# A change to a kernel

A Trainium2 kernel in raw Bass. Each change is traced through the code before it is run; then its result is given, and at the end why.

## The inputs

From the reference program:

~~~python
D_MODEL = 1024
BATCH = 1
SEQ = 1024
DEPTH = 1
DEC_BATCH = 8
DEC_SEQ = 1
PAST_LEN = 2048
PAGE_SIZE = 128
HEAD_DIM = 64
NSA_HEADS = 8
NSA_GROUPS = 2
HPG = NSA_HEADS // NSA_GROUPS
ROT_DIM = HEAD_DIM // 4
ROPE_THETA = 500000.0
CMP_BLK = 32
CMP_STRIDE = 16
CMP_HID = HEAD_DIM
SLC_BLK = 64
N_SEL = 16
WINDOW = 512
Q_BLK = 128
HG_HEADS = 4
HG_FDIM = 128
HG_IDIM = 128
HG_CHUNK = 64
D_FF = 2816
CONV_W = 3
EPS = 1e-6
NEG = -1e30
NSA_WIDTH = NSA_HEADS * HEAD_DIM
KV_WIDTH = NSA_GROUPS * HEAD_DIM
HG_FWIDTH = HG_HEADS * HG_FDIM
HG_IWIDTH = HG_HEADS * HG_IDIM
IN_SPLITS = (NSA_WIDTH, KV_WIDTH, KV_WIDTH, KV_WIDTH, KV_WIDTH, KV_WIDTH, KV_WIDTH, 3 * NSA_HEADS,
             HG_FWIDTH, HG_FWIDTH, HG_IWIDTH, HG_IWIDTH, D_MODEL, D_MODEL)
N_IN = sum(IN_SPLITS)
kernel_name = 'nsa_hgrn2_gated_hybrid_step'
~~~

The reference program's inputs, by name, type and shape:

~~~text
x_prompt: float32 [1, 1024, 1024]
x_sample: float32 [8, 1, 1024]
cache_cmp_k: float32 [1, 160, 128, 2, 64]
cache_cmp_v: float32 [1, 160, 128, 2, 64]
cache_slc_k: float32 [1, 160, 128, 2, 64]
cache_slc_v: float32 [1, 160, 128, 2, 64]
cache_win_k: float32 [1, 8, 512, 2, 64]
cache_win_v: float32 [1, 8, 512, 2, 64]
state_hgrn: float32 [1, 8, 4, 128, 128]
state_ffn_conv: float32 [1, 8, 2, 2816]
page_table: int32 [8, 16]
c_prompt: float32 [1, 1024]
c_sample: float32 [8, 1024]
ada_w: float32 [1, 1024, 6144]
ada_b: float32 [1, 6144]
norm_attn: float32 [1, 1024]
norm_ffn: float32 [1, 1024]
w_in: float32 [1, 1024, 5400]
q_gain: float32 [1, 64]
k_gain: float32 [1, 3, 64]
cmp_w1: float32 [1, 2, 2048, 64]
cmp_w2: float32 [1, 2, 64, 64]
cmp_pe: float32 [1, 2, 32, 64]
hg_lb: float32 [2, 512]
hg_norm: float32 [1, 128]
w_br_nsa: float32 [1, 512, 1024]
w_br_hg: float32 [1, 512, 1024]
w_out: float32 [1, 1024, 1024]
w_up: float32 [1, 1024, 5632]
conv_w: float32 [1, 3, 2816]
conv_b: float32 [1, 2816]
w_down: float32 [1, 2816, 1024]
~~~

## The kernel

This version passes the check below. Parts that the changes do not touch are left out, as marked.

~~~python
import math
import numpy as np
import concourse.bass as bass
import concourse.mybir as mybir
F32 = mybir.dt.float32
F32R = mybir.dt.float32r
BF16 = mybir.dt.bfloat16
I32 = mybir.dt.int32
U32 = mybir.dt.uint32
U8 = mybir.dt.uint8
ALU = mybir.AluOpType
ACT = mybir.ActivationFunctionType
AX = mybir.AxisListType
P = 128
D = 1024
KT = D // P
SEQ = 1024
NB = 8
TOK = SEQ + NB
TT = SEQ // P
CH = TOK // 3
HD = 64
NH = 8
NG = 2
HPG = NH // NG
# ... lines 26 to 36 left out
NS_S = PAST // SLC + 1
WIN = 512
HGH = 4
DFF = 2816
FT = DFF // P
# ... lines 42 to 47 left out
SH1, SC1, G1, SH2, SC2, G2 = (KT * i for i in range(6))
class Core:
    pass
class Unit:
    def __init__(self, kind, t, h, lo, n, last):
        self.kind, self.t, self.h, self.lo, self.n, self.last = kind, t, h, lo, n, last
def rows_of(t):
    return P if t < TT else NB
class Chain:
    def __init__(self, sem):
        self.sem, self.base, self.n, self.per = sem, 0, 0, None
    def link(self, eng, ins):
        self.n += 1
        ins.then_inc(self.sem, 1)
        eng.wait_ge(self.sem, self.base + self.n)
    def enter(self, i, per):
        self.before = self.base + self.n
# ... lines 65 to 71 left out
    add = np.zeros((P, 2, P), np.float32)
# ... lines 73 to 106 left out
def allocate(nc):
# ... lines 108 to 120 left out
    s.xT, s.xT_r = view(x, 0, KT, TOK), x_short(0, KT, TOK)
    s.hT = sb("hT", [P, KT, TOK], F32R)
    s.ring, s.ring_short = region("ring", 8192)
    s.work, s.work_short = region("work", 25904)
    s.ident = sb("ident", [P, P], F32)
    s.identb = sb("identb", [P, P], BF16)
    s.ones = sb("ones", [P, P], F32)
    s.add = sb("add", [P, 2, P], BF16)
# ... lines 129 to 132 left out
    s.mod = sb("mod", [P, 6 * KT, NB + 1], F32)
    s.A1 = sb("A1", [P, KT, NB + 1], F32)
    s.A2 = sb("A2", [P, KT, NB + 1], F32)
    s.cT = sb("cT", [P, KT, NB + 1], F32)
    s.eps = sb("eps", [P, 1], F32)
    s.gidx = sb("gidx", [P, NB], U32)
    s.psall = nc.alloc_psum_tensor("psall", [P, 8 * 512], F32)
    s.ps = [s.psall[:, 512 * i:512 * (i + 1)] for i in range(8)]
    s.stage_sems = []
    def sem(name):
        s.stage_sems.append(nc.alloc_semaphore(name))
        return s.stage_sems[-1]
    s.sem = sem
    s.dve_chain = Chain(nc.alloc_semaphore("dve_chain"))
    s.act_chain = Chain(nc.alloc_semaphore("act_chain"))
    s.pool_chain = Chain(nc.alloc_semaphore("pool_chain"))
# ... lines 149 to 159 left out
def wait(eng, sem, value):
    if not isinstance(value, int) or value > 0:
        eng.wait_ge(sem, value)
# ... lines 163 to 166 left out
def view(t, start, *shape):
    n = 1
    for x in shape:
        n *= x
    v = t[:, start:start + n]
    if len(shape) == 1:
        return v
    names = "abcd"[:len(shape)]
# ... lines 175 to 181 stand in the diff
    c_tm = view(s.work, 9472, D)
    add_f = view(s.work, 10496, 2, P)
    panel = [view(s.ring, 2048 * i, KT, 256) for i in range(4)]
    x_in, c_in = s.sem("m_x_in"), s.sem("m_c_in")
    loaded = [s.sem(f"m_loaded{i}") for i in range(4)]
    panel_used, tr_done = s.sem("m_panel_used"), s.sem("m_tr_done")
    evac_v, evac_a, ada_done = s.sem("m_evac_v"), s.sem("m_evac_a"), s.sem("m_ada_done")
    ready = s.sem("m_cT_ready")
    ada = T["ada_w"].rearrange("(k p) n -> p k n", p=P)
    NGRP = 2 * (TT + 1)
    PANELS = G1 * P // 256
    s.spilled = s.sem("m_spilled")
    with nc.Block() as block:
        @block.sync
        def _(sp):
            sp.dma_start(s.ident[:, :], T["c_ident"]).then_inc(c_in, 16)
            sp.dma_start(c_tm[0:1, :], T["c_prompt"]).then_inc(c_in, 16)
            sp.dma_start(c_tm[1:NB + 1, :], T["c_sample"]).then_inc(c_in, 16)
            for n in range(PANELS):
                wait(sp, panel_used, n - 3)
                sp.dma_start(panel[n % 4], ada[:, :, n * 256:(n + 1) * 256]).then_inc(loaded[n % 4], 16)
            sp.wait_ge(evac_v, 3 + TT + 1)
            sp.wait_ge(evac_a, TT + 1)
            sp.dma_start(T["x_spill"], s.xT[:, :, :]).then_inc(s.spilled, 16)
        @block.scalar
        def _(act):
# ... lines 208 to 218 left out
            act.dma_start(s.rope[0:NB, TT, :], T["c_rope"][SEQ:TOK]).then_inc(x_in, 16)
            act.dma_start(s.gain[:, 0, :], T["q_gain"].partition_broadcast(P).rearrange("p a d -> p (a d)")).then_inc(x_in, 16)
            act.dma_start(s.gain[:, 1:4, :], T["k_gain"][0].partition_broadcast(P)).then_inc(x_in, 16)
            for g in range(1, NGRP, 2):
                t, half = g // 2, g % 2
                n = rows_of(t)
                act.wait_ge(tr_done, 4 + g)
# ... lines 226 to 237 stand in the diff
            for g in range(NGRP):
                t, half = g // 2, g % 2
                n = rows_of(t)
                if g < 2:
                    pe.wait_ge(evac_v, 3)
                elif g >= 4:
                    if g % 2:
                        pe.wait_ge(evac_a, (g - 4) // 2 + 1)
                    else:
                        pe.wait_ge(evac_v, 3 + (g - 4) // 2 + 1)
                for j in range(4):
                    k = 4 * half + j
# ... lines 250 to 264 stand in the diff
        def _(v):
            ch = s.dve_chain
            v.memset(s.ones[:, :], 1.0)
            ch.link(v, v.memset(s.eps[:, :], EPS))
            v.wait_ge(tr_done, 1)
            v.tensor_copy(s.cT[:, :, :], view(s.ps[1], 0, KT, 9)).then_inc(ready, 1)
# ... lines 271 to 275 left out
            v.tensor_copy(s.vec[:, 0:73], s.ps[2][:, 0:73]).then_inc(evac_v, 1)
            v.tensor_copy(s.conv[:, :, :], view(s.ps[3], 0, 4, FT)).then_inc(evac_v, 1)
            v.wait_ge(evac_v, 2)
            v.nop().then_inc(evac_v, 1)
            for g in range(0, NGRP, 2):
# ... lines 281 to 283 left out
                v.tensor_copy(s.xT[:, 4 * half:4 * half + 4, t * P:t * P + n],
                              view(s.ps[2 + g % 4], 0, 4, P)[:, :, 0:n]).then_inc(evac_v, 1)
            v.wait_ge(ada_done, 1)
            finish_modulation(s, v, 0, G1, s.ps[0])
            scale_gain(s, v, s.A1, SC1, 48)
def finish_modulation(s, v, first, end, ps):
    n = end - first
    s.dve_chain.link(v, v.tensor_tensor(s.mod[:, first:end, :], view(ps, 0, n, 9),
                                        bc(s.vec[:, first:end].unsqueeze(2), (P, n, 9)), ALU.add))
def scale_gain(s, v, A, scale, gain):
# ... lines 294 to 375 stand in the diff
        home, short = (s.ring, s.work), (s.ring_short, s.work_short)
        self.raw = [view(home[g % 2], 4096, KT, w) for g, (_, w) in enumerate(self.groups)]
        self.hi, self.lo = ([short[g % 2](at, KT, w) for g, (_, w) in enumerate(self.groups)] for at in (0, 4096))
        self.loaded = [s.sem(f"t_w{i}") for i in range(4)]
        self.w_in = T["w_in"][0].rearrange("(k p) n -> p k n", p=P)
    def load(self, eng, g):
        c, w = self.groups[g]
        eng.dma_start(self.raw[g], self.w_in[:, :, c:c + w]).then_inc(self.loaded[g], 16)
# ... lines 384 to 390 stand in the diff
    F = 21576
    sq = [view(s.work, F + 512 * i, 512) for i in range(2)]
# ... lines 393 to 400 left out
    squared, summed, rstd_ready = s.sem("t_squared"), s.sem("t_summed"), s.sem("t_rstd")
# ... lines 402 to 405 left out
    with nc.Block() as block:
        @block.gpsimd
        def _(pool):
# ... lines 409 to 420 stand in the diff
                st = kn[u % 2]
                sp.wait_ge(normed, u + 1)
                sp.wait_ge(copied, u + 1)
                rows = slice(t * P, t * P + P)
# ... lines 425 to 446 left out
        def _(pe):
# ... lines 448 to 464 left out
            for u in range(UNITS):
                g, t = u // NT, u % NT
                n, w = rows_of(t), groups[g][1]
                if t == 0:
                    pe.wait_ge(split, g + 1)
                if u >= n_psum:
                    pe.wait_ge(act_free, u - n_psum + 1)
# ... lines 472 to 477 stand in the diff
                turn(u - 1)
        @block.scalar
        def _(act):
            ch = s.act_chain
            def evacuate(u):
# ... lines 483 to 485 left out
                cols = slice(t * P, t * P + n)
                if g == 0:
                    src = view(s.ps[6 + u % 2], 0, HPG, P)[:, :, 0:n]
                    act.activation(s.qT[:, :, cols], src, ACT.Copy).then_inc(turn_read, 1)
# ... lines 490 to 495 stand in the diff
                ps = s.ps[u % n_psum]
                act.wait_ge(mm, u + 1)
# ... lines 498 to 504 left out
                if u >= 2:
                    act.wait_ge(summed, u - 1)
                if g == 0:
                    act.activation(sq[u % 2][0:n, :], ps[0:n, :], ACT.Square).then_inc(squared, 1)
# ... lines 509 to 518 left out
                act.wait_ge(squared, u + 1)
# ... lines 520 to 523 left out
                act.wait_ge(summed, u + 1)
                st = stat[u % 2]
                ch.link(act, act.activation(st[0:n, 8:16], st[0:n, 0:8], ACT.Ln, bias=s.eps[0:n, 0:1],
                                            scale=1.0 / HD))
                act.activation(st[0:n, 16:24], st[0:n, 8:16], ACT.Exp, scale=-0.5).then_inc(rstd_ready, 1)
        @block.vector
        def _(v):
            ch = s.dve_chain
            for i in range(2):
                ch.link(v, v.memset(stat[i], 1.0))
            ch.link(v, v.tensor_scalar(s.gain[:, 0, :], s.gain[:, 0, :], SCALE, None, ALU.mult))
            def cut_weights(g):
# ... lines 536 to 547 stand in the diff
                    cut_weights(u // NT + 1)
                g, t = u // NT, u % NT
                n = rows_of(t)
                ps, st, sqt = s.ps[u % n_psum], stat[u % 2], sq[u % 2]
# ... lines 552 to 561 left out
                v.wait_ge(squared, u + 1)
                sums = st[0:n, 0:kinds * heads].rearrange("p (k h) -> p k h", k=kinds)
                v.tensor_reduce(sums, parts(sqt), AX.X, ALU.add).then_inc(summed, 1)
                v.wait_ge(rstd_ready, u + 1)
                shape = (n, kinds, heads, HD)
                rstd = st[0:n, 16:16 + kinds * heads].rearrange("p (k h) -> p k h", k=kinds).unsqueeze(3)
# ... lines 568 to 594 left out
def stage_compress(nc, s, T):
# ... lines 596 to 612 left out
    evac_a, evac_v = s.sem("c_evac_a"), s.sem("c_evac_v")
    lift, summed, gelu, placed = s.sem("c_lift"), s.sem("c_summed"), s.sem("c_gelu"), s.sem("c_placed")
# ... lines 615 to 639 left out
        def _(sp):
            for a in range(2):
                for r in range(2):
                    sp.dma_start(w1[:, a, :, r * HD:(r + 1) * HD],
                                 T["cmp_w1"][0, a, r * 1024:(r + 1) * 1024].rearrange("(e q) h -> q e h", q=P)
                                 ).then_inc(small, 16)
                sp.dma_start(w2[0:HD, a, :], T["cmp_w2"][0, 0]).then_inc(small, 16)
            sp.dma_start(pe_rows[0:32, :], T["cmp_pe"][0].rearrange("a (r q) d -> (a r) (q d)", q=2)).then_inc(small, 16)
            sp.dma_start(w2[0:HD, 2, :], T["cmp_w2"][0, 1]).then_inc(small, 16)
            sp.dma_start(sub, T["c_sub"]).then_inc(small, 16)
            sp.dma_start(pages.bitcast(I32), T["page_rows"]).then_inc(small, 16)
            for a, src in enumerate((T["p_ck"], T["p_cv"])):
                sp.dma_start(rows[a][0:NSUB_P].rearrange("p t c -> p (t c)"),
                             src[0, 0].rearrange("(n t) g d -> n (t g d)", t=CMP_STRIDE)).then_inc(prompt_in[a], 16)
        @block.gpsimd
        def _(pool):
            pool.wait_ge(idx_ready, 1)
            for b in range(NB):
                for a, src in enumerate((T["cache_cmp_k"], T["cache_cmp_v"])):
                    pool.wait_ge(turned, 4 * (2 * b + a) + 4)
                    pool.indirect_dma_start(
                        out=rows[a].rearrange("p t c -> p (t c)"), out_offset=None,
                        in_=src[0].rearrange("n (j t) g d -> (n j) (t g d)", t=CMP_STRIDE),
                        in_offset=bass.IndirectOffsetOnAxis(ap=s.gidx[:, b:b + 1], axis=0)).then_inc(rows_in[a], 16)
# ... lines 664 to 766 left out
    part = view(s.ring, 5120, 512)
# ... lines 768 to 814 left out
        def _(sp):
            sp.dma_start(cmp_add_f, T["c_cmp_add"]).then_inc(masks_in, 16)
            sp.dma_start(cmp_mul, T["c_cmp_mul"]).then_inc(masks_in, 16)
        @block.gpsimd
        def _(pool):
            for new, old in ((T["s_wk"], T["cache_win_k"]), (T["s_wv"], T["cache_win_v"])):
                pool.dma_start(new[0, :, 0:WIN - 1].rearrange("b t g d -> b (t g d)"),
                               old[0, :, 1:WIN].rearrange("b t g d -> b (t g d)")).then_inc(window_out, 16)
            pool.wait_ge(window_out, 32)
# ... lines 824 to 1023 left out
    turned, evac_v, evac_a = s.sem("d_turned"), s.sem("d_evac_v"), s.sem("d_evac_a")
# ... lines 1025 to 1031 left out
        def _(sp):
            sp.dma_start(gate, T["gate_rows"].rearrange("b (h c) -> (b h) c", c=3)).then_inc(small, 16)
            sp.dma_start(own, T["c_own"]).then_inc(small, 16)
            sp.dma_start(over[0:NC_S], T["c_over"]).then_inc(small, 16)
            sp.dma_start(lower, T["c_lower"]).then_inc(small, 16)
            sp.wait_ge(turned, 4 * NB)
            for b in range(NB):
                sp.dma_start(win_keys[b], T["cache_win_k"][0, b].rearrange("(p t) g d -> p t (g d)", t=4)).then_inc(wk_in, 16)
            sp.wait_ge(vals_used, NB)
            for b in range(NB):
                sp.dma_start(win_vals[b], T["cache_win_v"][0, b].rearrange("(p t) g d -> p t (g d)", t=4)).then_inc(wv_in, 16)
# ... lines 1043 to 1284 left out
def stage_hgrn(nc, s, T):
    kinds = (C_HQ, C_HF, C_HG)
    w_in = T["w_in"][0].rearrange("(k p) n -> p k n", p=P)
    raw = [view(s.ring, 2048 * i + 1024, KT, P) for i in range(2)]
    w_hi, w_lo = ([s.ring_short(2048 * i + at, KT, P) for i in range(2)] for at in (0, 1024))
# ... lines 1290 to 1293 left out
    S = view(s.ring, 7168, TT, P)
# ... lines 1295 to 1301 left out
    dec, dec_d, ssq, rstd, lnv = (st[:, 24 + 8 * i:32 + 8 * i] for i in range(5))
    od, sqd, lnd, rstd_d, part = (st[:, 64 + 8 * i:72 + 8 * i] for i in range(5))
    w_loaded = [s.sem(f"g_w{i}") for i in range(2)]
    cut, split = s.sem("g_cut"), s.sem("g_split")
# ... lines 1306 to 1313 left out
    rstd_ready, o_ready, o_scaled, o_turned, o_read = (s.sem(f"g_{n}") for n in ("rstd", "o", "o_scaled", "o_turned", "o_read"))
# ... lines 1315 to 1318 left out
    with nc.Block() as block:
        @block.sync
        def _(sp):
            sp.dma_start(kdT.bitcast(I32), T["c_levels"]).then_inc(masks_in, 16)
            for h in range(HGH):
                for i, c in enumerate(kinds):
                    j = 3 * h + i
                    wait(sp, projected, 3 * (j - 1))
                    sp.dma_start(raw[j % 2], w_in[:, :, c + h * P:c + (h + 1) * P]).then_inc(w_loaded[j % 2], 16)
# ... lines 1328 to 1334 left out
            def take_low(j):
                pool.wait_ge(cut, j + 1)
                low(pool, w_lo[j % 2], raw[j % 2], w_hi[j % 2]).then_inc(split, 1)
# ... lines 1338 to 1480 left out
        def _(v):
# ... lines 1482 to 1520 left out
            def attend(h, u):
# ... lines 1522 to 1558 left out
                if u == 3:
                    v.wait_ge(updates, h + 1)
                    wait(v, states_out, 32 * h)
                    src = view(s.psall, 6 * 512, TT, P)
# ... lines 1563 to 1596 left out
def stage_mix(nc, s, T):
# ... lines 1598 to 1602 left out
    raw = [view(t, at + 2048, 2, KT, P) for t, at in base]
    w_hi, w_lo = ([short(at + o, 2, KT, P) for short, at in ((s.ring_short, 0), (s.work_short, 16512))]
                  for o in (0, 2048))
    w_br = [view(t, at + 4096, 2, 4, P) for t, at in base]
    panel = [view(s.ring, 5120 + 1024 * i, KT, P) for i in range(2)]
    sig = [view(s.work, 21632 + 1032 * i, TOK) for i in range(2)]
    part = view(s.work, 23696, TOK)
    mix = view(s.work, 8256, KT * TOK)
    loaded = [s.sem(f"x_loaded{i}") for i in range(2)]
    panel_in = [s.sem(f"x_panel_in{i}") for i in range(2)]
    panel_used, ada_done, cut, split = s.sem("x_panel_used"), s.sem("x_ada_done"), s.sem("x_cut"), s.sem("x_split")
    free_a, free_v, product_done = s.sem("x_free_a"), s.sem("x_free_v"), s.sem("x_product")
    LATE = G1
    with nc.Block() as block:
# ... lines 1617 to 1642 left out
        def _(pool):
            with pool.Fori(0, KT // 2) as i:
                for h in range(2):
                    pool.wait_ge(cut, 2 * i + h + 1)
                    low(pool, w_lo[h], raw[h], w_hi[h]).then_inc(split, 1)
        @block.tensor
        def _(pe):
            def modulate(n, q):
                pe.wait_ge(panel_in[q % 2], 32 * n + 16 * (q // 2) + 16)
                for k in range(KT):
                    last = pe.matmul(s.ps[6][:, bass.ds((4 * n + q) * 9, 9)], panel[q % 2][:, k, :], s.cT[:, k, :],
                                     start=(k == 0), stop=(k == KT - 1))
                last.then_inc(panel_used, 1)
            with pe.Fori(0, KT // 2) as i:
                for h in range(2):
                    n = 2 * i + h
                    pe.wait_ge(split, n + 1)
                    for kind in range(4):
                        branch = kind // 2
                        for c in range(3):
# ... lines 1663 to 1669 left out
                            else:
                                src = s.oH if branch else s.oN
# ... lines 1672 to 1678 left out
        def _(act):
            act.sem_inc(free_a, 3)
            with act.Fori(0, KT // 2) as i:
                for h in range(2):
                    n = 2 * i + h
                    for branch in range(2):
                        act.wait_ge(free_v, 6 * n + (3 if branch else 1))
                        for c in range(3):
                            act.wait_ge(product_done, 12 * n + 6 * branch + c + 1)
                            act.activation(sig[branch][:, c * CH:(c + 1) * CH], s.ps[c][:, 0:CH],
                                           ACT.Sigmoid).then_inc(free_a, 1)
        @block.vector
        def _(v):
# ... lines 1692 to 1717 left out
            for h in range(2):
                body(KT - 2 + h, h, 0, False)
# ... lines 1720 to 1726 stand in the diff
    w_hi, w_lo = ([s.ring_short(2048 * i + at, KT, P) for i in range(2)] for at in (0, 1024))
    part = view(s.ring, 4096, NB)
    loaded = [s.sem(f"w_loaded{i}") for i in range(2)]
# ... lines 1730 to 1735 stand in the diff
            for n in range(2):
                sp.dma_start(raw[n], w[:, :, n * P:(n + 1) * P]).then_inc(loaded[n], 16)
            sp.dma_start(s.xT[:, :, :], T["x_spill"]).then_inc(x_in, 16)
            for n in range(2, KT):
                sp.wait_ge(made, 3 * (n - 1))
                sp.dma_start(raw[n % 2], w[:, :, n * P:(n + 1) * P]).then_inc(loaded[n % 2], 16)
        @block.gpsimd
        def _(pool):
            for n in range(KT):
                if n == 1:
                    for k in range(2, KT, 3):
                        pool.wait_ge(mix_cut, k + 1)
                        low(pool, mix_lo[:, k, :], mix[:, k, :], mix_hi[:, k, :]).then_inc(mix_ready_p, 1)
                pool.wait_ge(cut, n + 1)
                low(pool, w_lo[n % 2], raw[n % 2], w_hi[n % 2]).then_inc(split, 1)
        @block.tensor
# ... lines 1752 to 1759 stand in the diff
                            pe.wait_ge(mix_ready_p, (k + 1) // 3)
                        else:
                            pe.wait_ge(mix_ready, k + 1 - (k + 1) // 3)
                        for c in range(3):
                            cols = slice(c * CH, (c + 1) * CH)
                            last = product(pe, s.ps[c][:, 0:CH], (w_hi[0][:, k, :], w_lo[0][:, k, :]),
                                           (mix_hi[:, k, cols], mix_lo[:, k, cols]), k == 0, k == KT - 1)
                            if k == KT - 1:
# ... lines 1768 to 1781 stand in the diff
            def cut_weights(n):
                v.wait_ge(loaded[n % 2], 16 * (n // 2 + 1))
                high(v, w_hi[n % 2], raw[n % 2]).then_inc(cut, 1)
            cut_weights(0)
            cut_weights(1)
            for k in range(KT):
                if k % 3 != 2:
                    v.wait_ge(mix_cut, k + 1)
                    low(v, mix_lo[:, k, :], mix[:, k, :], mix_hi[:, k, :]).then_inc(mix_ready, 1)
# ... lines 1791 to 1797 stand in the diff
                    last = v.scalar_tensor_tensor(out=at, in0=ps[:, 0:m], scalar=s.mod[:, G1 + n, 0:1], in1=at,
                                                  op0=ALU.mult, op1=ALU.add)
                    if c < 2:
                        last.then_inc(added, 1)
                ch.link(v, v.tensor_tensor(part, ps[:, m:CH], s.mod[:, G1 + n, 1:NB + 1], ALU.mult))
                ch.link(v, v.tensor_tensor(s.xT[:, n, SEQ:TOK], s.xT[:, n, SEQ:TOK], part, ALU.add))
                v.nop().then_inc(added, 1)
                if n + 2 < KT:
                    cut_weights(n + 2)
class UpWeights:
    def __init__(self, s, T):
        self.raw = [view(s.ring, 4096 * f + 2048, 2, KT, P) for f in range(2)]
        self.split = [[s.ring_short(4096 * f + 2048 * i, 2, KT, P) for i in range(2)] for f in range(2)]
        self.rows = view(s.work, 19208, DFF)
        self.loaded, self.rows_in = [s.sem(f"f_up_in{i}") for i in range(2)], s.sem("f_rows_in")
        self.w_up = T["w_up"].rearrange("(k p) n -> p k n", p=P)
        self.state = T["state_ffn_conv"]
    def load(self, sp, f, h):
        for part in range(2):
            sp.dma_start(self.raw[h][:, part], self.w_up[:, :, bass.ds(part * DFF + f * P, P)]).then_inc(self.loaded[h], 16)
    def load_ahead(self, sp):
# ... lines 1819 to 1825 stand in the diff
    a = [view(s.work, 12384 + 2064 * i, 2, TOK) for i in range(2)]
    aH, aL = ([s.work_short(at + 2064 * i, 2, TOK) for i in range(2)] for at in (8256, 12384))
    u = view(s.work, 16512, SEQ + 2)
    y = view(s.work, 17540, TOK)
    tails = view(s.work, 18572, FT * (NB + 2))
    bufT = view(s.work, 18792, FT * 2 * NB)
    dec = view(s.work, 19144, KT, NB)
    rows = up_weights.rows
    raw_d = view(s.work, 19208 + 2048, 2, D)
    wd = [s.work_short(19208 + 2048 * i, 2, D) for i in range(2)]
    raw_u, wu, up_in, load_up = up_weights.raw, up_weights.split, up_weights.loaded, up_weights.load
    dn_in, up_cut, dn_cut = s.sem("f_dn_in"), s.sem("f_up_cut"), s.sem("f_dn_cut")
    up_split, dn_split, a_ready = s.sem("f_up_split"), s.sem("f_dn_split"), s.sem("f_a_ready")
    u_made, v_made, d_made, added = s.sem("f_u_made"), s.sem("f_v_made"), s.sem("f_d_made"), s.sem("f_added")
# ... lines 1840 to 1843 left out
    def groups(eng, body, per=None, ch=None):
# ... lines 1845 to 1853 left out
    with nc.Block() as block:
        @block.sync
        def _(sp):
# ... lines 1857 to 1862 stand in the diff
                    f = 2 * g + 2 + h
                    sp.wait_ge(v_made, 3 * (f - 1))
# ... lines 1865 to 1872 left out
        def _(pool):
            pool.dma_start(T["s_cf"][0, :, 0], T["state_ffn_conv"][0, :, 1]).then_inc(buf_out, 16)
            def low_up(f, h):
                pool.wait_ge(up_cut, f + 1)
                low(pool, wu[h][1], raw_u[h], wu[h][0]).then_inc(up_split, 1)
# ... lines 1878 to 1896 left out
        def _(pe):
            pe.sem_inc(d_made, 1)
            pe.wait_ge(up_weights.rows_in, 16)
# ... lines 1900 to 1904 left out
            def body(g, par, up, down):
                for h in range(2 if up else 0):
                    f = 2 * g + h
                    pe.wait_ge(up_split, f + 1)
                    for part, (read, made) in enumerate(((u_read, u_made), (v_read, v_made))):
                        pe.wait_ge(read, 3 * f + 1)
# ... lines 1911 to 1916 stand in the diff
                if down:
                    pe.wait_ge(dn_split, g)
                    pe.wait_ge(a_ready, 2 * g)
                    for n in range(KT):
                        for c in range(3):
                            cols = slice(c * CH, (c + 1) * CH)
                            pe.wait_ge(added, 24 * (g - 1) + 3 * n + c + 1)
# ... lines 1924 to 1928 left out
            pe.wait_ge(added, 24 * GR + 2)
# ... lines 1930 to 1935 left out
                    last.then_inc(turned, 1)
# ... lines 1937 to 1942 stand in the diff
                for h in range(2 if up else 0):
                    f = 2 * g + h
                    act.wait_ge(conv_v, f + 1)
                    for c in range(3):
                        m = CH if c < 2 else CH - NB
                        act.wait_ge(u_made, 3 * f + c + 1)
                        last = act.activation(u[:, 2 + c * CH:2 + c * CH + m], s.ps[c][:, 0:m], ACT.Copy)
# ... lines 1950 to 1955 left out
                    tap, bias = conv[:, bass.ds(2 * FT + f, 1)], conv[:, bass.ds(3 * FT + f, 1)]
                    act.wait_ge(v_read, 3 * f + 1)
                    act.activation(y[:, 0:SEQ], u[:, 2:SEQ + 2], ACT.Identity, scale=tap, bias=bias)
                    act.activation(y[:, SEQ:TOK], tails[:, bass.ds(10 * f + 2, NB)], ACT.Identity, scale=tap,
                                   bias=bias).then_inc(conv_a, 1)
# ... lines 1961 to 1964 left out
        def _(v):
# ... lines 1966 to 1971 stand in the diff
            v.wait_ge(copied, 1)
# ... lines 1973 to 1983 stand in the diff
                ch.link(v, v.scalar_tensor_tensor(out=y[:, 0:SEQ], in0=u[:, 1:SEQ + 1], scalar=taps[1],
# ... lines 1985 to 1987 left out
                yd = y[:, SEQ:TOK]
# ... lines 1989 to 1992 left out
            def hidden(f, h, par):
                whole, hi, lo = (t[par][:, h, :] for t in (a, aH, aL))
                v.wait_ge(silu_done, f + 1)
                for c in range(3):
                    cols = slice(c * CH, (c + 1) * CH)
                    v.wait_ge(v_made, 3 * f + c + 1)
# ... lines 1999 to 2005 left out
            def body(g, par, up, down, more=True):
                if up:
                    cut_up(2 * g + 1, 1, g + 1)
                if down:
                    v.wait_ge(dn_in, 16 * g)
                    v.wait_ge(d_made, 24 * (g - 1) + 1)
                    high(v, wd[0], raw_d).then_inc(dn_cut, 1)
# ... lines 2013 to 2018 left out
                if down:
                    for n in range(KT):
                        for c in range(3):
                            m = CH if c < 2 else CH - NB
                            ps = s.ps[6 + (3 * n + c) % 2]
                            v.wait_ge(d_made, 24 * (g - 1) + 3 * n + c + 2)
                            if c == 2:
                                ch.link(v, v.tensor_tensor(dec[:, n, :], dec[:, n, :], ps[:, m:CH], ALU.add))
                            at = x[:, n, c * CH:c * CH + m]
                            v.scalar_tensor_tensor(out=at, in0=ps[:, 0:m], scalar=s.mod[:, G2 + n, 0:1], in1=at,
# ... lines 2029 to 2035 stand in the diff
                body(2 * i + 1, 1, True, True)
# ... lines 2037 to 2041 left out
            v.wait_ge(added, 24 * GR + 2)
# ... lines 2043 to 2048 left out
def stage_output(nc, s, T):
# ... lines 2050 to 2052 left out
    with nc.Block() as block:
        @block.tensor
        def _(pe):
            for t in range(TT + 1):
                n = rows_of(t)
                for half in range(2):
                    g = 2 * t + half
                    wait(pe, done[half], t - 3)
                    for j in range(4):
                        last = pe.transpose(s.ps[g % 8][0:n, j * P:(j + 1) * P],
                                            s.xT[:, 4 * half + j, t * P:t * P + n], s.ident[:, :])
                    last.then_inc(turned, 1)
        def copy_half(eng, copy, half):
            for t in range(TT + 1):
                n = rows_of(t)
                eng.wait_ge(turned, 2 * t + half + 1)
                wait(eng, sent[t % 2], 16 * (t // 2))
                copy(y[t % 2][0:n, 512 * half:512 * (half + 1)], s.ps[(2 * t + half) % 8][0:n, :]).then_inc(done[half], 1)
        @block.vector
        def _(v):
            copy_half(v, v.tensor_copy, 0)
        @block.scalar
        def _(act):
            copy_half(act, lambda o, i: act.activation(o, i, ACT.Copy), 1)
        @block.sync
        def _(sp):
            for t in range(TT + 1):
                for half in range(2):
                    sp.wait_ge(done[half], t + 1)
                dst = T["y_prompt"][0, t * P:(t + 1) * P] if t < TT else T["y_sample"][:, 0]
                sp.dma_start(dst, y[t % 2][0:rows_of(t), :]).then_inc(sent[t % 2], 16)
            for b in range(2):
# ... lines 2085 to 2104 stand in the diff
        "norm_attn", "norm_ffn", "w_in", "q_gain", "k_gain", "cmp_w1", "cmp_w2", "cmp_pe", "hg_lb", "hg_norm",
        "w_br_nsa", "w_br_hg", "w_out", "w_up", "conv_w", "conv_b", "w_down"]
_OUTS = [("y_prompt", (1, SEQ, D)), ("y_sample", (NB, 1, D)),
# ... lines 2108 to 2117 left out
    arrays, T = {}, {}
# ... lines 2119 to 2122 left out
        T[name] = nc.dram_tensor(f"in_{name}", a.shape, mybir.dt.from_np(a.dtype), kind="ExternalInput").ap()
    for name, shape in _OUTS:
        T[name] = nc.dram_tensor(f"out_{name}", shape, F32, kind="ExternalOutput").ap()
# ... lines 2126 to 2135 left out
~~~

## The check

Each version is built for the chip and then run in the instruction-level simulator with its race detector on. The run must end, and the outputs must be finite and agree with the reference within bounds. A version can fail by a data race, a semaphore race, a deadlock, NaN or inf, wrong values, a read of memory that it has not written, or a refusal by the build. The simulator fills memory that was never written with NaN and refuses most reads of bytes that still belong to an earlier tile.

## Change 1, to the kernel above

~~~diff
--- before.py
+++ after.py
@@ -175,7 +175,64 @@
     return v.rearrange(f"p ({' '.join(names)}) -> p {' '.join(names)}", **dict(zip(names, shape)))
 def bc(ap, shape):
     return ap.to_broadcast(list(shape))
-def stage_modulation(nc, s, T):
+def high(eng, hi, src):
+    return eng.tensor_copy(hi, src)
+def low(eng, lo, src, hi):
+    return eng.tensor_tensor(lo, src, hi, ALU.subtract)
+def product(pe, out, w, x, first, last):
+    pe.matmul(out, w[0], x[0], start=first, stop=False)
+    pe.matmul(out, w[0], x[1], start=False, stop=False)
+    return pe.matmul(out, w[1], x[0], start=False, stop=last)
+class Norm:
+    def __init__(self, s, name, A, shift, t, lo, sq, logs, rstd, part, banks):
+        self.s, self.A, self.shift, self.t, self.lo = s, A, shift, t, lo
+        self.sq, self.logs, self.rstd, self.part, self.banks = sq, logs, rstd, part, banks
+        self.squared, self.summed, self.rstd_ready = (s.sem(f"{name}_{x}") for x in ("squared", "summed", "rstd"))
+        self.scaled, self.hi_ready, self.ready = (s.sem(f"{name}_{x}") for x in ("scaled", "hi", "ready"))
+    def square(self, act, k):
+        wait(act, self.summed, k - 1)
+        act.activation(self.sq[k % 2], self.s.xT[:, k, :], ACT.Square).then_inc(self.squared, 1)
+    def sum(self, pe, k):
+        pe.wait_ge(self.squared, k + 1)
+        for c in range(3):
+            last = pe.matmul(self.s.ps[self.banks[c]][:, 0:CH], self.s.ones[:, :], self.sq[k % 2][:, c * CH:(c + 1) * CH],
+                             start=(k == 0), stop=(k == KT - 1))
+        last.then_inc(self.summed, 1)
+    def root(self, act):
+        s = self.s
+        act.wait_ge(self.summed, KT)
+        for c in range(3):
+            last = act.activation(self.logs[:, c * CH:(c + 1) * CH], s.ps[self.banks[c]][:, 0:CH], ACT.Ln,
+                                  bias=s.eps[:, 0:1], scale=1.0 / D)
+        s.act_chain.link(act, last)
+        act.activation(self.rstd, self.logs, ACT.Exp, scale=-0.5).then_inc(self.rstd_ready, 1)
+        act.wait_ge(self.rstd_ready, 1)
+    def take_high(self, act):
+        s = self.s
+        for k in range(KT):
+            act.wait_ge(self.scaled, k + 1)
+            act.activation(s.hT[:, k, 0:SEQ], self.t[:, k, 0:SEQ], ACT.Identity,
+                           bias=s.mod[:, self.shift + k, 0:1]).then_inc(self.hi_ready, 1)
+    def scale_and_take_low(self, v):
+        s, ch, t = self.s, self.s.dve_chain, self.t
+        dec = slice(SEQ, TOK)
+        part = self.part
+        ch.link(v, v.tensor_tensor(part, s.xT[:, :, dec], self.A[:, :, 1:NB + 1], ALU.mult))
+        ch.link(v, v.tensor_tensor(part, part, bc(self.rstd[:, dec].unsqueeze(1), (P, KT, NB)), ALU.mult))
+        ch.link(v, v.tensor_tensor(t[:, :, dec], part, s.mod[:, self.shift:self.shift + KT, 1:NB + 1], ALU.add))
+        ch.link(v, high(v, s.hT[:, :, dec], t[:, :, dec]))
+        ch.link(v, low(v, self.lo[:, :, dec], t[:, :, dec], s.hT[:, :, dec]))
+        def take_low(k):
+            v.wait_ge(self.hi_ready, k + 1)
+            v.scalar_tensor_tensor(out=self.lo[:, k, 0:SEQ], in0=t[:, k, 0:SEQ], scalar=s.mod[:, self.shift + k, 0:1],
+                                   in1=s.hT[:, k, 0:SEQ], op0=ALU.add, op1=ALU.subtract).then_inc(self.ready, 1)
+        for k in range(KT):
+            v.scalar_tensor_tensor(out=t[:, k, 0:SEQ], in0=s.xT[:, k, 0:SEQ], scalar=self.A[:, k, 0:1],
+                                   in1=self.rstd[:, 0:SEQ], op0=ALU.mult, op1=ALU.mult).then_inc(self.scaled, 1)
+            if k >= 1:
+                take_low(k - 1)
+        take_low(KT - 1)
+def stage_modulation(nc, s, T, norm, projections):
     x_tm = view(s.work, 0, TT + 1, D)
     rows = view(s.work, 9216, P)
     crow = view(s.work, 9344, P)
@@ -226,12 +283,28 @@
                 act.activation(s.xT[:, 4 * half:4 * half + 4, t * P:t * P + n],
                                view(s.ps[2 + g % 4], 0, 4, P)[:, :, 0:n], ACT.Copy).then_inc(evac_a, 1)
             act.wait_ge(x_in, 224)
+            act.wait_ge(evac_v, 3 + TT + 1)
+            act.wait_ge(evac_a, TT + 1)
+            for k in range(KT):
+                norm.square(act, k)
+            norm.root(act)
         @block.tensor
         def _(pe):
             pe.wait_ge(c_in, 48)
             for k in range(KT):
                 last = pe.transpose(s.ps[1][:, 9 * k:9 * k + 9], c_tm[0:9, k * P:(k + 1) * P], s.ident[0:9, 0:9])
             last.then_inc(tr_done, 1)
+            def modulate(n):
+                pe.wait_ge(loaded[n % 4], 16 * (n // 4 + 1))
+                for h in range(2):
+                    for k in range(KT):
+                        last = pe.matmul(s.ps[0][:, (2 * n + h) * 9:(2 * n + h + 1) * 9],
+                                         panel[n % 4][:, k, h * P:(h + 1) * P], s.cT[:, k, :],
+                                         start=(k == 0), stop=(k == KT - 1))
+                last.then_inc(panel_used, 1)
+            pe.wait_ge(ready, 1)
+            for n in range(2):
+                modulate(n)
             pe.wait_ge(x_in, 224)
             pe.transpose(s.ps[2][:, 0:73], rows[0:73, :], s.ident[0:73, 0:73]).then_inc(tr_done, 1)
             pe.transpose(s.ps[3][:, 0:88], crow[0:88, :], s.ident[0:88, 0:88]).then_inc(tr_done, 1)
@@ -250,15 +323,12 @@
                     last = pe.transpose(s.ps[2 + g % 4][:, j * P:j * P + n], x_tm[0:n, t, k * P:(k + 1) * P],
                                         s.ident[0:n, 0:n])
                 last.then_inc(tr_done, 1)
-            pe.wait_ge(ready, 1)
-            for n in range(PANELS):
-                pe.wait_ge(loaded[n % 4], 16 * (n // 4 + 1))
-                for h in range(2):
-                    for k in range(KT):
-                        last = pe.matmul(s.ps[0][:, (2 * n + h) * 9:(2 * n + h + 1) * 9],
-                                         panel[n % 4][:, k, h * P:(h + 1) * P], s.cT[:, k, :],
-                                         start=(k == 0), stop=(k == KT - 1))
-                last.then_inc(panel_used, 1)
+            for n in range(2, 5):
+                modulate(n)
+            for k in range(KT):
+                norm.sum(pe, k)
+            for n in range(5, PANELS):
+                modulate(n)
             pe.wait_ge(panel_used, PANELS)
             pe.sem_inc(ada_done, 1)
         @block.vector
@@ -294,82 +364,6 @@
     ch = s.dve_chain
     ch.link(v, v.tensor_scalar(A[:, :, :], s.mod[:, scale:scale + KT, :], 1.0, None, ALU.add))
     ch.link(v, v.tensor_tensor(A[:, :, :], A[:, :, :], bc(s.vec[:, gain:gain + KT].unsqueeze(2), (P, KT, 9)), ALU.mult))
-def high(eng, hi, src):
-    return eng.tensor_copy(hi, src)
-def low(eng, lo, src, hi):
-    return eng.tensor_tensor(lo, src, hi, ALU.subtract)
-def product(pe, out, w, x, first, last):
-    pe.matmul(out, w[0], x[0], start=first, stop=False)
-    pe.matmul(out, w[0], x[1], start=False, stop=False)
-    return pe.matmul(out, w[1], x[0], start=False, stop=last)
-def stage_norm(nc, s, name, A, shift, hi, lo, lo_r, load_ahead, spilled=None):
-    sq = [view(s.work, 8256 + 1032 * i, TOK) for i in range(2)]
-    lnv = view(s.work, 10320, TOK)
-    rstd = view(s.work, 11352, TOK)
-    tmp = view(s.work, 12384, KT, NB)
-    squared, summed, used = s.sem(f"{name}_squared"), s.sem(f"{name}_summed"), s.sem(f"{name}_used")
-    rstd_ready, scaled, shifted = s.sem(f"{name}_rstd"), s.sem(f"{name}_scaled"), s.sem(f"{name}_shifted")
-    cut = s.sem(f"{name}_cut")
-    h = lo
-    with nc.Block() as block:
-        @block.sync
-        def _(sp):
-            load_ahead(sp)
-        @block.scalar
-        def _(act):
-            ch = s.act_chain
-            for k in range(KT):
-                if k >= 2:
-                    act.wait_ge(used, k - 1)
-                act.activation(sq[k % 2], s.xT[:, k, :], ACT.Square).then_inc(squared, 1)
-            act.wait_ge(summed, 1)
-            for c in range(3):
-                last = act.activation(lnv[:, c * CH:(c + 1) * CH], s.ps[c][:, 0:CH], ACT.Ln,
-                                      bias=s.eps[:, 0:1], scale=1.0 / D)
-            ch.link(act, last)
-            act.activation(rstd, lnv, ACT.Exp, scale=-0.5).then_inc(rstd_ready, 1)
-            for k in range(KT):
-                act.wait_ge(scaled, k + 1)
-                act.activation(h[:, k, 0:SEQ], h[:, k, 0:SEQ], ACT.Identity,
-                               bias=s.mod[:, shift + k, 0:1]).then_inc(shifted, 1)
-            act.wait_ge(shifted, KT)
-        @block.tensor
-        def _(pe):
-            for k in range(KT):
-                pe.wait_ge(squared, k + 1)
-                for c in range(3):
-                    last = pe.matmul(s.ps[c][:, 0:CH], s.ones[:, :], sq[k % 2][:, c * CH:(c + 1) * CH],
-                                     start=(k == 0), stop=(k == KT - 1))
-                last.then_inc(used, 1)
-            pe.wait_ge(used, KT)
-            pe.sem_inc(summed, 1)
-        @block.vector
-        def _(v):
-            ch = s.dve_chain
-            def split(k):
-                v.wait_ge(shifted, k + 1)
-                high(v, hi[:, k, :], lo[:, k, :]).then_inc(cut, 1)
-                v.wait_ge(cut, k + 1)
-                if k % 3:
-                    ch.link(v, low(v, lo_r[:, k, :], lo[:, k, :], hi[:, k, :]))
-            v.wait_ge(rstd_ready, 1)
-            if spilled:
-                v.wait_ge(spilled, 16)
-            ch.link(v, v.tensor_tensor(tmp, s.xT[:, :, SEQ:TOK], A[:, :, 1:NB + 1], ALU.mult))
-            ch.link(v, v.tensor_tensor(tmp, tmp, bc(rstd[:, SEQ:TOK].unsqueeze(1), (P, KT, NB)), ALU.mult))
-            ch.link(v, v.tensor_tensor(h[:, :, SEQ:TOK], tmp, s.mod[:, shift:shift + KT, 1:NB + 1], ALU.add))
-            for k in range(KT):
-                v.scalar_tensor_tensor(out=h[:, k, 0:SEQ], in0=s.xT[:, k, 0:SEQ], scalar=A[:, k, 0:1],
-                                       in1=rstd[:, 0:SEQ], op0=ALU.mult, op1=ALU.mult).then_inc(scaled, 1)
-                if k >= 1:
-                    split(k - 1)
-            split(KT - 1)
-        @block.gpsimd
-        def _(pool):
-            ch = s.pool_chain
-            for k in range(0, KT, 3):
-                pool.wait_ge(cut, k + 1)
-                ch.link(pool, low(pool, lo_r[:, k, :], lo[:, k, :], hi[:, k, :]))
 class TokenMajorWeights:
     def __init__(self, s, T):
         self.groups = ((C_Q, 512), (C_KC, 384), (C_VS, 408), (C_HI, 512))
@@ -384,7 +378,7 @@
     def load_ahead(self, sp):
         self.load(sp, 0)
         self.load(sp, 1)
-def stage_token_major(nc, s, T, weights):
+def stage_token_major(nc, s, T, weights, norm):
     groups, raw, w_hi, w_lo, w_loaded = weights.groups, weights.raw, weights.hi, weights.lo, weights.loaded
     cut, split = s.sem("t_cut"), s.sem("t_split")
     w_in = T["w_in"][0].rearrange("(k p) n -> p k n", p=P)
@@ -409,12 +403,15 @@
             def take_low(g):
                 pool.wait_ge(cut, g + 1)
                 low(pool, w_lo[g], raw[g], w_hi[g]).then_inc(split, 1)
+            take_low(0)
+            take_low(1)
             for g in (2, 3):
                 pool.wait_ge(mm, (g - 1) * NT)
                 weights.load(pool, g)
                 take_low(g)
         @block.sync
         def _(sp):
+            weights.load_ahead(sp)
             for u in range(NT, 3 * NT):
                 g, t = u // NT, u % NT
                 n = rows_of(t)
@@ -472,6 +469,8 @@
                     pe.wait_ge(dve_free, u - n_psum + 1)
                 cols = slice(t * P, t * P + n)
                 for k in range(KT):
+                    if u == 0:
+                        pe.wait_ge(norm.ready, k + 1)
                     last = product(pe, s.ps[u % n_psum][0:n, 0:w], (s.hT[:, k, cols], s.xT_r[:, k, cols]),
                                    (w_hi[g][:, k, :], w_lo[g][:, k, :]), k == 0, k == KT - 1)
                 last.then_inc(mm, 1)
@@ -490,6 +489,7 @@
                 else:
                     dst = s.ksT if g == 1 else s.kwT
                     act.activation(dst[:, cols], s.ps[6 + u % 2][:, 0:n], ACT.Copy).then_inc(turn_read, 1)
+            norm.take_high(act)
             for u in range(UNITS):
                 g, t = u // NT, u % NT
                 n = rows_of(t)
@@ -536,12 +536,9 @@
                 v.wait_ge(w_loaded[g], 16)
                 high(v, w_hi[g], raw[g]).then_inc(cut, 1)
             cut_weights(0)
-            v.wait_ge(cut, 1)
-            low(v, w_lo[0], raw[0], w_hi[0]).then_inc(split, 1)
+            v.wait_ge(s.spilled, 16)
+            norm.scale_and_take_low(v)
             cut_weights(1)
-            v.wait_ge(split, 1)
-            v.wait_ge(cut, 2)
-            low(v, w_lo[1], raw[1], w_hi[1]).then_inc(split, 1)
             for u in range(3 * NT):
                 if u in (NT + 6, 2 * NT + 6):
                     v.wait_ge(mm, (u // NT) * NT)
@@ -1720,7 +1717,7 @@
             v.wait_ge(ada_done, 1)
             finish_modulation(s, v, LATE, 6 * KT, s.ps[6])
             scale_gain(s, v, s.A2, SC2, 56)
-def stage_out_projection(nc, s, T):
+def stage_out_projection(nc, s, T, norm):
     w = T["w_out"].rearrange("(k p) n -> p k n", p=P)
     mix, mix_hi, mix_lo = view(s.work, 8256, KT, TOK), s.work_short(16512, KT, TOK), s.work_short(8256, KT, TOK)
     raw = [view(s.ring, 2048 * i + 1024, KT, P) for i in range(2)]
@@ -1730,6 +1727,7 @@
     x_in, cut, split = s.sem("w_x_in"), s.sem("w_cut"), s.sem("w_split")
     mix_ready, mix_cut, made, added = s.sem("w_mix_ready"), s.sem("w_mix_cut"), s.sem("w_made"), s.sem("w_added")
     mix_ready_p = s.sem("w_mix_ready_p")
+    BANKS = 5
     with nc.Block() as block:
         @block.sync
         def _(sp):
@@ -1752,8 +1750,6 @@
         def _(pe):
             for n in range(KT):
                 pe.wait_ge(split, n + 1)
-                if n >= 2:
-                    pe.wait_ge(added, 3 * (n - 1))
                 if n == 0:
                     for k in range(KT):
                         if k % 3 == 2:
@@ -1768,14 +1764,22 @@
                                 last.then_inc(made, 1)
                 for c in range(3 if n else 0):
                     cols = slice(c * CH, (c + 1) * CH)
+                    wait(pe, added, 3 * n + c - BANKS + 1)
                     for k in range(KT):
-                        last = product(pe, s.ps[3 * (n % 2) + c][:, 0:CH], (w_hi[n % 2][:, k, :], w_lo[n % 2][:, k, :]),
+                        last = product(pe, s.ps[(3 * n + c) % BANKS][:, 0:CH], (w_hi[n % 2][:, k, :], w_lo[n % 2][:, k, :]),
                                        (mix_hi[:, k, cols], mix_lo[:, k, cols]), k == 0, k == KT - 1)
                     last.then_inc(made, 1)
+                if n >= 1:
+                    norm.sum(pe, n - 1)
+            norm.sum(pe, KT - 1)
         @block.scalar
         def _(act):
             for k in range(KT):
                 act.activation(mix_hi[:, k, :], mix[:, k, :], ACT.Copy).then_inc(mix_cut, 1)
+            for n in range(KT):
+                act.wait_ge(added, 3 * n + 3)
+                norm.square(act, n)
+            norm.root(act)
         @block.vector
         def _(v):
             ch = s.dve_chain
@@ -1791,7 +1795,7 @@
             v.wait_ge(x_in, 16)
             for n in range(KT):
                 for c in range(3):
-                    ps = s.ps[3 * (n % 2) + c]
+                    ps = s.ps[(3 * n + c) % BANKS]
                     v.wait_ge(made, 3 * n + c + 1)
                     m = CH if c < 2 else CH - NB
                     at = s.xT[:, n, c * CH:c * CH + m]
@@ -1819,7 +1823,7 @@
         sp.dma_start(self.rows[0:2 * NB, :], self.state[0].rearrange("b j f -> (b j) f")).then_inc(self.rows_in, 16)
         self.load(sp, 0, 0)
         self.load(sp, 1, 1)
-def stage_ffn(nc, s, T, up_weights):
+def stage_ffn(nc, s, T, up_weights, norm):
     GR = FT // 2
     w_dn = T["w_down"].rearrange("(g e p) n -> p (g e) n", e=2, p=P)
     hi, lo = s.hT, s.work_short(0, KT, TOK)
@@ -1857,6 +1861,7 @@
             def load_down(g):
                 sp.wait_ge(d_made, 24 * g + 1)
                 sp.dma_start(raw_d, w_dn[:, bass.ds(2 * g, 2), :]).then_inc(dn_in, 16)
+            up_weights.load_ahead(sp)
             sp.wait_ge(copied, 1)
             with sp.Fori(0, GR - 1) as g:
                 for h in range(2):
@@ -1911,6 +1916,8 @@
                         for c in range(3):
                             cols = slice(c * CH, (c + 1) * CH)
                             for k in range(KT):
+                                if isinstance(f, int) and f == part == c == 0:
+                                    pe.wait_ge(norm.ready, k + 1)
                                 last = product(pe, s.ps[3 * part + c][:, 0:CH], [w[:, part, k, :] for w in wu[h]],
                                                (hi[:, k, cols], lo[:, k, cols]), k == 0, k == KT - 1)
                             last.then_inc(made, 1)
@@ -1937,6 +1944,7 @@
         @block.scalar
         def _(act):
             ch = s.act_chain
+            norm.take_high(act)
             act.wait_ge(copied, 1)
             act.sem_inc(u_read, 1)
             def body(g, par, up, down):
@@ -1966,6 +1974,13 @@
             ch = s.dve_chain
             ch.link(v, v.memset(u[:, 0:2], 0.0))
             v.memset(dec, 0.0)
+            def cut_up(f, h, times):
+                v.wait_ge(up_in[h], 32 * times)
+                if not (isinstance(f, int) and f < 2):
+                    v.wait_ge(v_made, 3 * (f - 1))
+                high(v, wu[h][0], raw_u[h]).then_inc(up_cut, 1)
+            norm.scale_and_take_low(v)
+            cut_up(0, 0, 1)
             v.wait_ge(turned, 1)
             v.tensor_copy(bufT.rearrange("p (f j b) -> p f j b", j=2, b=NB),
                           view(s.ps[6], 0, FT, NB, 2).rearrange("p f b j -> p f j b")).then_inc(copied, 1)
@@ -1973,11 +1988,6 @@
             v.sem_inc(v_read, 1)
             v.sem_inc(conv_v, 1)
             v.sem_inc(added, 2)
-            def cut_up(f, h, times):
-                v.wait_ge(up_in[h], 32 * times)
-                if not (isinstance(f, int) and f < 2):
-                    v.wait_ge(v_made, 3 * (f - 1))
-                high(v, wu[h][0], raw_u[h]).then_inc(up_cut, 1)
             def convolve(f):
                 v.wait_ge(conv_a, f + 1)
                 taps = [conv[:, bass.ds(j * FT + f, 1)] for j in range(2)]
@@ -2029,7 +2039,6 @@
                                                    op0=ALU.mult, op1=ALU.add).then_inc(added, 1)
                 if up:
                     hidden(2 * g + 1, 1, par)
-            cut_up(0, 0, 1)
             body(0, 0, True, False)
             with v.Fori(0, GR // 2 - 1) as i:
                 ch.enter(i, 2 * (8 + KT))
@@ -2085,20 +2094,22 @@
                 sp.wait_ge(sent[b], 16 * len(range(b, TT + 1, 2)))
 def program(nc, T):
     s = allocate(nc)
-    stage_modulation(nc, s, T)
     projections = TokenMajorWeights(s, T)
-    stage_norm(nc, s, "n1", s.A1, SH1, s.hT, s.xT, s.xT_r, projections.load_ahead, s.spilled)
-    stage_token_major(nc, s, T, projections)
+    norm = Norm(s, "n1", s.A1, SH1, s.xT, s.xT_r, [view(s.work, 10760 + 1032 * i, TOK) for i in range(2)],
+                view(s.work, 12824, TOK), view(s.work, 13856, TOK), view(s.work, 14888, KT, NB), (1, 6, 7))
+    stage_modulation(nc, s, T, norm, projections)
+    stage_token_major(nc, s, T, projections, norm)
     stage_compress(nc, s, T)
     stage_prompt_attention(nc, s, T)
     recycle(nc, s)
     stage_decode_attention(nc, s, T)
     stage_hgrn(nc, s, T)
     stage_mix(nc, s, T)
-    stage_out_projection(nc, s, T)
-    up = UpWeights(s, T)
-    stage_norm(nc, s, "n2", s.A2, SH2, s.hT, view(s.work, 0, KT, TOK), s.work_short(0, KT, TOK), up.load_ahead)
-    stage_ffn(nc, s, T, up)
+    norm = Norm(s, "n2", s.A2, SH2, view(s.work, 0, KT, TOK), s.work_short(0, KT, TOK),
+                [view(s.ring, 4104 + 1032 * i, TOK) for i in range(2)], view(s.ring, 6168, TOK),
+                view(s.work, 24768, TOK), view(s.work, 25800, KT, NB), (5, 6, 7))
+    stage_out_projection(nc, s, T, norm)
+    stage_ffn(nc, s, T, UpWeights(s, T), norm)
     stage_output(nc, s, T)
 _INS = ["x_prompt", "x_sample", "cache_cmp_k", "cache_cmp_v", "cache_slc_k", "cache_slc_v", "cache_win_k",
         "cache_win_v", "state_hgrn", "state_ffn_conv", "page_table", "c_prompt", "c_sample", "ada_w", "ada_b",
~~~

### Trace

1. Hunks in diff order.
 - `high`, `low`, `product` move up; class `Norm` is new, with six semaphores, `sq`, `logs`, `rstd`, `part` and three banks.
 - `stage_modulation`: ACT squares and roots; PE runs `modulate` for panels 0-1, the transposes, panels 2-4, the sums, then panels 5-7.
 - `stage_norm` is removed.
 - `stage_token_major`: Pool takes both first lows, SP loads ahead, PE waits `norm.ready`, ACT runs `take_high`, DVE runs `scale_and_take_low`.
 - `stage_out_projection`: banks rotate modulo 5, and sums and squares are interleaved.
 - `stage_ffn`: load-ahead, `norm.ready`, `take_high` and scaling move in; `cut_up` moves earlier.
 - `program`: new buffers and banks (1,6,7) and (5,6,7).

2. Modulation space, in words. `x_tm` is 0-9216, `rows` to 9344, `crow` to 9472, `c_tm` to 10496, `add_f` to 10752. Norm 1 has `sq` 10760-12824, `logs` to 13856, `rstd` to 14888, `part` to 14952. These are disjoint, and below 25904.

3. Does ACT square before `xT` is whole? It waits `evac_v` for 3+8+1=12 and `evac_a` for 9. DVE increments three times before the loop and nine times in it (g=0,2..16); ACT increments nine times (g=1..17). Both counts are the full ones. `eps` and `ones` are written by DVE before that, and `eps` is linked, so the same wait covers ACT's bias. PE reads `ones` only after `squared`, hence later still.

4. Panel order. SP loads panel n after `panel_used` reaches n-3: panel 4 needs 1, panel 7 needs 4. PE uses 0 and 1 first, which needs `ready`; DVE gives it after `tr_done` 1 alone, before any `x_in`. Panels 2-4 follow the transposes, so the count reaches 5 before the sums. Could SP's spill or the sums lock? The sums need `squared`, which needs evacuations only. No cycle.

5. Banks in modulation. Bank 0 holds the modulation groups; each is opened and closed before the next, so clearing the bank's has_written bits harms no open sum. Bank 1 held the transposed c; DVE's copy increments `ready`, and PE waited for it before `norm.sum` starts there. Banks 6 and 7 are new to this block. ACT's root reads 1, 6, 7 while PE writes bank 0: different banks, which the Trainium skill's PSUM page allows.

6. `sq` reuse: `square(k)` waits `summed >= k-1`. k=0,1 skip; k=2 needs 1, meaning sum(0) done; k=7 needs 6, sum(5), the last user of slot 1. The increment rides the third matmul, and the tensor engine page has matmuls completing in program order.

7. Token-major, norm 1 in place (`t` and `xT` are one buffer). DVE waits `s.spilled` 16 before the first write to `t`, so the spill has finished reading. For k: DVE writes t[k], `scaled`; ACT waits k+1 and writes hT[k], `hi_ready`; DVE waits that and writes lo[k] over t[k]. First trip: scaled 1, scaled 2, take_low(0) on hi_ready 1. Last: take_low(7) on hi_ready 8. Is the shift lost, since t no longer holds it? `op0=ALU.add` with the same `s.mod` column restores it before subtracting hT. The decode columns already hold the shift and are cut by five linked steps. The value is right.

8. PE at u=0 waits `norm.ready` k+1; every later unit follows 8. Decode columns precede the first `scaled`, so they are covered. Could an evacuation overwrite `rstd` or `part`, whatever left-out buffers share the region? No unit finishes before ready 8, after DVE's last `rstd` read. Load-ahead fills ring 4096-8192 and work 4096-7168, clear of 10760-14952.

9. Weights: `cut` 1 precedes the scaling, `cut` 2 follows it; Pool's `take_low(0)` and `take_low(1)` wait 1 and 2 and give `split` 1 and 2. PE waits `split` g+1. Previously DVE supplied those two; the total is unchanged. The operands are SBUF, as in g=2,3, so Pool may take them. Of the other compute engines DVE's scaling needs only ACT, whose first work is `take_high`; the spill and SP's first load, which it also waits for, wait for nothing in this block: no cycle.

10. Out-projection banks. Group i=3n+c uses i%5, and n=0 uses 0,1,2. PE waits `added >= i-4`: i=3,4 skip (banks 3, 4 fresh); i=5 returns to bank 0 and needs 1; i=12 needs 8, groups 0-7 added; i=23 needs 19, and its bank 3 was group 18, the nineteenth. DVE reads the same index. For c=2 the increment comes from a `nop`, which the PSUM page says is no completion signal by itself. Here the two `ch.link` waits ahead of it hold DVE until the later tensor_tensor finished, so the `scalar_tensor_tensor` before it is finished too.

11. The removed `added` wait for n>=2 might also have guarded the weight slots. SP reloads on `made`, DVE cuts n+2 only after `made` 3n+3, and PE waits `split`. That closes it.

12. Interleaved sums: `norm.sum(0)` comes after groups 3-5 and needs squared 1, hence `added` 3, hence `made` 3, already given. Last, sum(7) needs `added` 24 after group 23. ACT's squares come after all `mix_hi` copies and wait 3n+3, covering the decode columns. Banks 5-7 are outside the five.

13. Space there: DVE's `part` is ring 4096-4104, `sq` 4104-6168, `logs` to 7200; raw weights end at 4096. `mix_hi` ends at 24768, where `rstd` starts, to 25800; `part` ends at 25864, under 25904.

14. FFN. Load-ahead now follows the block end, so `sq` and `logs` are dead when raw lands at ring 6144. `rows` is 19208-22024 and `raw_d` ends at 23304, clear of `rstd`. DVE's `cut_up(0,0,1)` waits `up_in` 32, given by two DMAs of SP's load. PE's row transposes need only `rows_in`, so `turned` does not depend on the norm. The chained test `f == part == c == 0` holds once, at the first group; all later products follow it on PE. How PE's left-out `groups` calls body 0 is not printed; DVE's printed call passes the integer 0.

15. Operand check: ACT writing `hT` in F32R is like its existing `mix_hi` copy; `scalar_tensor_tensor` has both inputs at partition 0. `eps`, `A2` and `mod` exist from earlier stages, and each rstd is finished through `act.wait_ge(self.rstd_ready, 1)`.

16. Weighing: no fault followed. The riskiest new access is PE's reuse of five rotating banks, closed by `wait(pe, added, 3 * n + c - BANKS + 1)`; next is the in-place `xT`, closed by `v.wait_ge(s.spilled, 16)` and `hi_ready`. A pass is expected, with small doubt left for unprinted lines.

Verdict before the run: it passes the check (chance of passing: 85 in 100).

### Result

The version passed the check.

## Why change 1 passed

A near version failed with a data race:

~~~text
RaceCondition: Single-core race (core 0)
WRITE(ring) without proper synchronization with prior op READ(ring) which is DVE instruction #1430, but this WRITE is only synchronized with DVE instructions through #1425. The current op is SDMA packets on HWDGE queue of SP (qSPDynamicHW) engines 0,1,2,3,4,5,6,7,8,9,10,11,12,13,14,15 (#193 on engine 0).
Prior Instruction I-14981 : DVE TensorTensor wait:S[dve_chain]>=472 out=[dt.float32@work_set+1024:[[25904, 128], [1032, 8], [1, 8]]] in=[dt.float32@ring_set+6168:[[8192, 128], [1, 64]], dt.float32@mod_set+217:[[432, 128], [9, 8], [1, 8]]] op=AluOpType.add  update:S[dve_chain]++1
[cut]
~~~

From that version to this one:

~~~diff
--- before.py
+++ after.py
@@ -185,7 +185,7 @@
     return pe.matmul(out, w[1], x[0], start=False, stop=last)
 class Norm:
-    def __init__(self, s, name, A, shift, t, lo, sq, logs, rstd, banks):
+    def __init__(self, s, name, A, shift, t, lo, sq, logs, rstd, part, banks):
         self.s, self.A, self.shift, self.t, self.lo = s, A, shift, t, lo
-        self.sq, self.logs, self.rstd, self.banks = sq, logs, rstd, banks
+        self.sq, self.logs, self.rstd, self.part, self.banks = sq, logs, rstd, part, banks
         self.squared, self.summed, self.rstd_ready = (s.sem(f"{name}_{x}") for x in ("squared", "summed", "rstd"))
         self.scaled, self.hi_ready, self.ready = (s.sem(f"{name}_{x}") for x in ("scaled", "hi", "ready"))
@@ -217,5 +217,5 @@
         s, ch, t = self.s, self.s.dve_chain, self.t
         dec = slice(SEQ, TOK)
-        part = self.logs[:, 0:KT * NB].rearrange("p (k b) -> p k b", b=NB)
+        part = self.part
         ch.link(v, v.tensor_tensor(part, s.xT[:, :, dec], self.A[:, :, 1:NB + 1], ALU.mult))
         ch.link(v, v.tensor_tensor(part, part, bc(self.rstd[:, dec].unsqueeze(1), (P, KT, NB)), ALU.mult))
@@ -2097,5 +2097,5 @@
     projections = TokenMajorWeights(s, T)
     norm = Norm(s, "n1", s.A1, SH1, s.xT, s.xT_r, [view(s.work, 10760 + 1032 * i, TOK) for i in range(2)],
-                view(s.work, 12824, TOK), view(s.work, 13856, TOK), (1, 6, 7))
+                view(s.work, 12824, TOK), view(s.work, 13856, TOK), view(s.work, 14888, KT, NB), (1, 6, 7))
     stage_modulation(nc, s, T, norm, projections)
     stage_token_major(nc, s, T, projections, norm)
@@ -2108,5 +2108,5 @@
     norm = Norm(s, "n2", s.A2, SH2, view(s.work, 0, KT, TOK), s.work_short(0, KT, TOK),
                 [view(s.ring, 4104 + 1032 * i, TOK) for i in range(2)], view(s.ring, 6168, TOK),
-                view(s.work, 24768, TOK), (5, 6, 7))
+                view(s.work, 24768, TOK), view(s.work, 25800, KT, NB), (5, 6, 7))
     stage_out_projection(nc, s, T, norm)
     stage_ffn(nc, s, T, UpWeights(s, T), norm)
~~~

The likeliest break was the scratch for the eight decode columns in `scale_and_take_low`. For norm 2, `logs` is `view(s.ring, 6168, TOK)`, and the up weights' `raw[1]` starts at ring 4096+2048=6144 and runs to 8192, so it covers `logs`. That is harmless while ACT's root, in the out-projection's block, is the last user of `logs`: `up_weights.load_ahead(sp)` now stands in the next block, `stage_ffn`.

The near version put `part` in `self.logs[:, 0:KT * NB]`. DVE touches `part` inside `stage_ffn`, the same block in which SP issues the load, and no wait orders the two. The message names that pair: a DVE TensorTensor with `op=AluOpType.add` reading `ring_set+6168`, 64 elements, and adding `mod`, which is the third line on `part`; the writer is a DMA on SP's queue.

Here `part = self.part` is `view(s.work, 25800, KT, NB)`: 64 words to 25864, under 25904, above `rstd` (24768 to 25800) and outside the ring. The rule comes from the message: a DMA's write needs synchronization with a compute instruction's earlier read of the same bytes.

On a chip. No chip run of this version is shown, and a pass in the simulator leaves that open.

The trace in hindsight. The forecast was right. Steps 13 and 14 decided it: 13 places `part` at the end of `work`, and 14 says `sq` and `logs` are dead when raw lands at ring 6144. Step 14 does not name `part` as the buffer that has to stay out of the ring, though 13 gives its place.

Step 13's ranges meet at ring 4096 without overlapping, so it holds. Step 4 is too narrow in "which needs evacuations only": ACT also waits `x_in` 224, and from k=2 each square waits `summed`, as step 6 says; its conclusion that there is no cycle holds, because each sum needs only its own square. Step 8 rests on left-out buffers, and step 14 on `groups`, which is not printed; the simulator's pass settles both for the simulator.

To carry over. When a load-ahead moves into the block that still runs the previous stage's arithmetic, check every scratch buffer that this arithmetic touches, aliases of dead buffers included, against the load's destination.
